# A change to a kernel

A Trainium2 kernel in Tile for eight cores. Each change is traced through the code before it is run; then its result is given, and at the end why.

## The inputs

From the reference program:

~~~python
D_MODEL = 2048
BATCH = 1
SEQ = 1024
DEPTH = 1
GRID_W = 64
CTX_LEN = 256
N_MOD = 6
ATT_HEADS = 8
ATT_HEAD_DIM = 64
ATT_V_DIM = 2 * ATT_HEAD_DIM
QK_WIDTH = ATT_HEADS * 2 * ATT_HEAD_DIM
ATT_WIDTH = ATT_HEADS * ATT_V_DIM
Q_BLOCK = 128
ROPE_BASE = 10000.0
AXIS_ROT = ATT_HEAD_DIM // 2
POOL_WINDOWS = (2, 4, 8, 16)
POOL_GROUPS = len(POOL_WINDOWS)
POOL_WIDTH = D_MODEL // 4
POOL_GROUP_DIM = POOL_WIDTH // POOL_GROUPS
CONV_WIDTH = D_MODEL // 4
CONV_K = 3
MIX_WIDTH = ATT_WIDTH + POOL_WIDTH + CONV_WIDTH
IN_WIDTH = 2 * QK_WIDTH + ATT_WIDTH + POOL_WIDTH + 3 * CONV_WIDTH
SPLIT_POINTS = (QK_WIDTH, 2 * QK_WIDTH, 2 * QK_WIDTH + ATT_WIDTH,
                2 * QK_WIDTH + ATT_WIDTH + POOL_WIDTH,
                2 * QK_WIDTH + ATT_WIDTH + POOL_WIDTH + CONV_WIDTH,
                2 * QK_WIDTH + ATT_WIDTH + POOL_WIDTH + 2 * CONV_WIDTH)
N_EXPERTS = 16
EXPERT_FF = 1024
CAP_FACTOR = 2
EPS = 1e-6
kernel_name = 'hybrid_parallel_group_dit_block'
def setup_float32(seed: int = 0) -> dict:
    key = jax.random.key(0)
    ks = jax.random.split(key, 24)
    nrm = lambda k, s: jax.random.normal(k, s, jnp.float32)
    D, L = D_MODEL, DEPTH
    return {
        'x': nrm(ks[0], (BATCH, SEQ, D)),
        'c': nrm(ks[1], (BATCH, D)),
        'ctx': nrm(ks[2], (BATCH, CTX_LEN, D)),
        'c_ctx': nrm(ks[3], (D,)),
        'w_ada': nrm(ks[4], (L, D, N_MOD * D)) * (0.5 * D ** -0.5),
        'b_ada': nrm(ks[5], (L, N_MOD * D)) * 0.02,
        'norm1_g': 1.0 + 0.02 * nrm(ks[6], (L, D)),
        'norm2_g': 1.0 + 0.02 * nrm(ks[7], (L, D)),
        'w_in': nrm(ks[8], (L, D, IN_WIDTH)) * D ** -0.5,
        'w_out': nrm(ks[9], (L, MIX_WIDTH, D)) * MIX_WIDTH ** -0.5,
        'lambda_q1': 0.1 * nrm(ks[10], (L, ATT_HEAD_DIM)),
        'lambda_k1': 0.1 * nrm(ks[11], (L, ATT_HEAD_DIM)),
        'lambda_q2': 0.1 * nrm(ks[12], (L, ATT_HEAD_DIM)),
        'lambda_k2': 0.1 * nrm(ks[13], (L, ATT_HEAD_DIM)),
        'subln_g': 1.0 + 0.02 * nrm(ks[14], (L, ATT_V_DIM)),
        'pool_w': nrm(ks[15], (L, POOL_GROUPS, POOL_GROUP_DIM, POOL_GROUP_DIM)) * POOL_GROUP_DIM ** -0.5,
        'pool_scale': 1.0 + 0.1 * nrm(ks[16], (L, POOL_WIDTH)),
        'conv_w': nrm(ks[17], (L, CONV_K, CONV_WIDTH)) * CONV_K ** -0.5,
        'w_router': nrm(ks[18], (L, D, N_EXPERTS)) * D ** -0.5,
        'w_gate': nrm(ks[19], (L, N_EXPERTS, D, EXPERT_FF)) * D ** -0.5,
        'w_up': nrm(ks[20], (L, N_EXPERTS, D, EXPERT_FF)) * D ** -0.5,
        'w_down': nrm(ks[21], (L, N_EXPERTS, EXPERT_FF, D)) * EXPERT_FF ** -0.5,
        'final_g': 1.0 + 0.02 * nrm(ks[22], (D,)),
    }
def setup_float32(seed=0):
    import zlib
    import numpy as np
    out = dict(_drawn_inputs(seed))
    spreads = {}
    factors = {'norm1_g': 6.595,
     'norm2_g': 28.19,
     'lambda_q1': 200.0,
     'lambda_k1': 2.9,
     'lambda_q2': 47.152,
     'lambda_k2': 25.696,
     'subln_g': 174.259,
     'pool_scale': 22.465,
     'final_g': 22.914,
     'ctx': 2.851,
     'c_ctx': 4.211}
    for name, (base, spread) in spreads.items():
        noise = np.random.default_rng([zlib.crc32(name.encode()), seed]).standard_normal(out[name].shape)
        drawn = base * np.exp(spread * noise) if base else spread * noise
        out[name] = __import__('jax').numpy.asarray(drawn.astype(out[name].dtype))
    for name, factor in factors.items():
        out[name] = (out[name] * factor).astype(out[name].dtype)
    return out
def setup_inputs():
    return {k: jnp.asarray(v).astype(jnp.bfloat16) for k, v in setup_float32(0).items()}
~~~

## The kernel

This version passes the check below. Parts that the changes do not touch are left out, as marked.

~~~python
import numpy as np
import concourse.bass as bass
from concourse import mybir
from concourse.replica_groups import get_cc_xor_peer_info
BF = mybir.dt.bfloat16
F16 = mybir.dt.float16
F32 = mybir.dt.float32
U32 = mybir.dt.uint32
ACT = mybir.ActivationFunctionType
ALU = mybir.AluOpType
AX = mybir.AxisListType
ALL = ("core_a", "core_b", "hbm")
G8 = [list(range(8))]
MIXS = 1.0 / 32.0
HS = 1.0 / 64.0
EPS = 1e-6
# ... lines 17 to 69 left out
def kernel(tc, ins, outs):
    nc = tc.nc
    mm = nc.tensor.matmul
    tr = nc.tensor.transpose
    act = nc.scalar.activation
    V = nc.vector
    P = nc.gpsimd
# ... lines 77 to 88 left out
    def coll(*sends):
        outs_ = [o for o, _, _ in sends]
        with tc.collective(replica_groups=G8, shared_outs=outs_, sems=len(sends)) as cc:
            incs = []
            for sem, (o, i, kw) in zip(cc.sems, sends):
                incs.append(cc.remote_dma_broadcast_einops(o, i, remote_sem=sem, **kw))
            for sem, inc, (o, _, _) in zip(cc.sems, incs, sends):
                cc.wait_inc(sem, inc, acquire=[o])
            return list(cc.triggers)
    def behind(dma, *insts):
        for i in insts:
            tc.add_manual_dep(dma.ins, i.ins.name, mybir.DependencyInfo(
                mybir.DependencyClass.Sync, mybir.DependencyReason.DATA), reason="load order")
    def order(a, b):
        tc.add_manual_dep(a.ins, b.ins.name, mybir.DependencyInfo(
            mybir.DependencyClass.NoSync, mybir.DependencyReason.DATA), reason="issue order")
    pid = nc.sync.partition_id()
    from contextlib import ExitStack
    with ExitStack() as es:
        per = es.enter_context(tc.sbuf_pool(name="per", bufs=1))
        arena = es.enter_context(tc.sbuf_pool(name="arena", bufs=1))
        dr = es.enter_context(tc.tile_pool(name="dr", bufs=1, space=bass.MemoryType.DRAM))
        def at(kb, shape, dt, name):
            return arena.tile(shape, dt, name=name, offset=int(kb * 1024))
        import itertools
        uid = itertools.count()
        def stile(slot, name):
            return at(8 * slot, [128, 4096], BF, name)
        wslot = [9, 10, 11, 12, 13, 14, 0, 1]
        dma = nc.sync.dma_start
        xmy = per.tile([128, 2048], BF, name="xmy")
        dma(out=xmy[:], in_=ins["x"][0])
        ctxmy = at(168, [32, 2048], BF, "ctxmy")
        dma(out=ctxmy[:], in_=ins["ctx"][0])
        cvec = per.tile([32, 128], BF, name="cvec")
        dma(out=cvec[0:16, :], in_=ins["c"][0].rearrange("(k p) -> k p", p=128))
        dma(out=cvec[16:32, :], in_=ins["c_ctx"].rearrange("(k p) -> k p", p=128))
        f16c = per.tile([128, 7, 128], F16, name="f16c")
        dma(out=f16c[:], in_=f16_d[:, :, :])
        id16 = f16c[:, 0, :]
        ones16 = f16c[:, 6, :]
        wada = ins["w_ada"][0].rearrange("(k p) (j c) -> p k j c", p=128, j=6)
        ada = {}
        def load_ada(j):
            t = stile(9 + j, f"ada{j}")
            v = t[:].rearrange("p (k c) -> p k c", k=16)
            d = dma(out=v, in_=wada[:, :, j, bass.ds(pid * 256, 256)])
# ... lines 136 to 139 left out
        vecs = per.tile([128, 128], BF, name="vecs")
        dma(out=vecs[0:96, :], in_=ins["b_ada"][0].rearrange("(k p) -> k p", p=128))
        dma(out=vecs[96:112, :], in_=ins["norm1_g"][0].rearrange("(k p) -> k p", p=128))
        dma(out=vecs[112:128, :], in_=ins["norm2_g"][0].rearrange("(k p) -> k p", p=128))
        f32c = per.tile([128, 2, 128], F32, name="f32c")
        dma(out=f32c[:], in_=f32_d[:, :, :])
        id32 = f32c[:, 0, :]
        win = ins["w_in"][0].rearrange("(k p) c -> p k c", p=128)
        wqk = at(48, [128, 16, 256], BF, "wqk")
        wvpc = at(56, [128, 16, 448], BF, "wvpc")
        lamv = per.tile([1, 4, 64], BF, name="lamv")
        sublng = per.tile([128, 128], BF, name="sublng")
        csT = at(120, [128, 2, 1024], F32, "csT")
        band = per.tile([128, 5, 128], F16, name="band")
# ... lines 154 to 160 stand in the diff
        fgs = per.tile([128, 256], F32, name="fgs")
        def load_rest(first):
            ds = [dma(out=wvpc[:, :, 0:128], in_=win[:, :, bass.ds(pid * 128 + 2048, 128)]),
                  dma(out=csT[:], in_=cs_d[:, :, :]),
                  dma(out=wvpc[:, :, 128:256], in_=win[:, :, bass.ds((pid // 2) * 128 + 3072, 128)])]
            for i in range(3):
                ds.append(dma(out=wvpc[:, :, 256 + 64 * i:320 + 64 * i],
                              in_=win[:, :, bass.ds(pid * 64 + 3584 + 512 * i, 64)]))
            for i, nme in enumerate(("lambda_q1", "lambda_k1", "lambda_q2", "lambda_k2")):
                ds.append(dma(out=lamv[:, i, :], in_=ins[nme][:, :]))
            ds.append(dma(out=sublng[:], in_=ins["subln_g"][:, :].to_broadcast([128, 128])))
            ds.append(dma(out=band[:], in_=band_d[bass.ds(pid, 1), :, :, :].rearrange("o p b t -> p (o b) t")))
            ds.append(dma(out=poolw[:], in_=ins["pool_w"][0, 0]))
# ... lines 174 to 181 stand in the diff
                ds.append(load_ada(j))
            ds.append(dma(out=finalg[:], in_=ins["final_g"][:].unsqueeze(0)[:, bass.ds(pid * 256, 256)].to_broadcast([128, 256])))
            for d in ds:
# ... lines 185 to 191 stand in the diff
        Ka = [at(136.5 + 2.5 * m, [65, 1280], F16, f"Ka{m}") for m in range(2)]
        VP = at(141.5, [128, 10, 260], F16, "VP")
        nlam = per.tile([128, 1], F32, name="nlam")
        gsub = per.tile([128, 128], F32, name="gsub")
        ps1 = tc.psum_pool(name="ps1", bufs=8)
# ... lines 197 to 204 left out
        junk2 = at(152, [32, 2048], BF, "junk2")
        warm = per.tile([1, 2], F32, name="warm")
        V.memset(warm[:], 1.0)
        act(warm[:, 1:2], warm[:, 0:1], ACT.Square)
        V.memset(ss[:], 1.0)
        act(junk[:], xmy[:, 0:1024], ACT.Square, accum_out=ss[:, 0:1])
        V.scalar_tensor_tensor(xt0j[:], xmy[:, 1024:2048], 1.0, xmy[:, 1024:2048], ALU.mult, ALU.mult,
                               accum_out=ss[:, 2:3])
        V.tensor_tensor(ss[:, 0:1], ss[:, 0:1], ss[:, 2:3], ALU.add)
# ... lines 214 to 216 left out
        V.tensor_scalar(rs[:], ss[:, 0:1], 1.0 / 2048, EPS, ALU.mult, ALU.add)
        P.tensor_tensor(rs[:], rs[:], mhalf[:, 0:1], ALU.pow)
        act(junk2[:], ctxmy[:], ACT.Square, accum_out=ssc[:])
        V.tensor_scalar(rc_[:], ssc[:], 1.0 / 2048, EPS, ALU.mult, ALU.add)
        P.tensor_tensor(rc_[:], rc_[:], mhalf[0:32, 0:1], ALU.pow)
        csil = per.tile([32, 128], F16, name="csil")
        act(csil[:], cvec[:], ACT.Silu)
        pt = acc((128, 32), F16)
        tr(pt[:], csil[:], id16[0:32, 0:32])
        scT = per.tile([128, 32], F16, name="scT")
        V.tensor_copy(scT[:], pt[:])
# ... lines 228 to 232 left out
        for h in range(4):
            hs_ = slice(h * 512, (h + 1) * 512)
            V.tensor_scalar(xh[:, hs_], xmy[:, hs_], rs[:, 0:1], None, ALU.mult)
            act(ch[:, hs_], ctxmy[:, hs_], ACT.Copy, scale=rc_[:])
            pt = acc((128, 4, 160), F16)
            for k in range(4):
                kk = h * 4 + k
                ti = tr(pt[:, k, 0:128], xh[:, kk * 128:(kk + 1) * 128], id16)
# ... lines 241 to 257 left out
        pt = acc((128, 128), F32)
        order(tr(pt[:], vecf[:], id32), ti)
        vT = per.tile([128, 128], F32, name="vT")
# ... lines 261 to 265 left out
        with tc.collective(replica_groups=G8, shared_outs=[t[:] for t in xT] + [M01[:]], sems=5) as cc:
# ... lines 267 to 272 left out
            nm01 = cc.remote_dma_broadcast_einops(M01[:], m01[:], remote_sem=cc.sems[4], repeat="R p f -> S p R f")
# ... lines 274 to 288 left out
        v3 = lambda ap: ap.rearrange("p (r k) -> p r k", k=2)
# ... lines 290 to 316 left out
        def values(i):
            pv = acc((128, 128))
            for k in range(16):
                a = cT[:, k, i * 128:(i + 1) * 128] if i < 2 else xT[k // 4][:, i - 2, k % 4, 0:128]
                mm(pv[:], a, wvpc[:, k, 0:128], start=(k == 0), stop=(k == 15))
            act(VP[:, i, 0:128], pv[:], ACT.Copy)
        idb = per.tile([128, 128], BF, name="idb")
        V.tensor_copy(idb[:], id16)
# ... lines 325 to 328 left out
        for dst, off, src, sc in ((Ks, 256, pk, 1.0), (Qs, 0, pq, 0.125)):
            for th in range(2):
                raw16 = at((160, 161)[th], [128, 512], F16, f"rah{off}{th}")
                act(raw16[:], src[th][:], ACT.Copy, scale=sc)
# ... lines 333 to 335 left out
                mm(psw[:], swap16[:], raw16[:], start=True, stop=True)
# ... lines 337 to 340 left out
                (P if th == 0 else V).tensor_tensor(dst[:, off + th * 512:off + (th + 1) * 512], t1[:], t2[:], ALU.add)
        wpT = at(152, [128, 16, 128], BF, "wpT")
        def fold(h):
            pt = acc((128, 4, 128), BF)
            for k in range(4):
                tr(pt[:, k, :], wvpc[:, 4 * h + k, 128:256], idb[:])
            act(wpT[:, 4 * h:4 * h + 4, :], pt[:], ACT.Copy)
        def folded(h):
            pf = acc((128, 8, 64))
            for k in range(8):
                mm(pf[:, k, :], wpT[:, 8 * h + k, :], poolw[:], start=True, stop=True)
# ... lines 352 to 359 left out
        psA = tc.psum_pool(name="psA", bufs=2, reuse_waits="tile")
        ppA = psA.__enter__()
        def one(shape, dt=F32):
            return ppA.tile(list(shape), dt, name="sB", tag="sB")
        cvf = at(120, [128, 8, 192], F32, "cvf")
        nm = per.tile([128, 2, 8], F32, name="nm")
        def score_rows(i):
# ... lines 367 to 373 stand in the diff
            for m in range(2):
                pr = one([1, 512])
                for i in range(4):
                    tr(pr[:, i * 128:(i + 1) * 128], nm[:, m, qh * 4 + i:qh * 4 + i + 1], id32)
                act(Qa[m][64:65, qh * 512:(qh + 1) * 512], pr[:], ACT.Copy)
        pTs = {}
        def exp_unit(qh, m, k0, n, tile):
# ... lines 381 to 386 left out
            for a in range(n):
                mm(tile[:, a * 512:(a + 1) * 512], Ka[m][:, (k0 + a) * 128:(k0 + a + 1) * 128],
                   Qa[m][:, qh * 512:(qh + 1) * 512], start=True, stop=True)
            t, a0 = pTs[qh, m][k0]
            act(t[:, a0:a0 + n, :].rearrange("p a b -> p (a b)"), tile[:, 0:n * 512], ACT.Exp)
        onesb3 = per.tile([3, 128], BF, name="onesb3")
# ... lines 393 to 419 stand in the diff
            for k in range(16):
                mm(pv[:], xT[k // 4][:, i, k % 4, 0:128], wvpc[:, k, 192:448], start=(k == 0), stop=(k == 15))
            act(VP[:, 2 + i, 130:194], pv[:, 0:64], ACT.Copy)
            act(cvf[:, i, :], pv[:, 64:256], ACT.Copy)
            if i < 7:
                score_rows(i + 1)
            if i == 2:
                lp = per.tile([1, 2, 64], F32, name="lp")
                lv = lamv[:].rearrange("o (a b) c -> o a b c", a=2)
                order(V.tensor_tensor(lp[:], lv[:, :, 0, :], lv[:, :, 1, :], ALU.mult), lastr)
                ls = per.tile([1, 2], F32, name="ls")
                V.tensor_reduce(ls[:], lp[:], AX.X, ALU.add)
# ... lines 432 to 434 left out
                V.tensor_scalar(l1[:], l1[:], -(0.8 - 0.6), None, ALU.add)
# ... lines 436 to 438 left out
                pnl = one((128, 1))
                mm(pnl[:], ones1[:], l1[:], start=True, stop=True)
                V.tensor_copy(nlam[:], pnl[:])
                order(V.tensor_scalar(gsub[:], sublng[:], 0.8 * MIXS, None, ALU.mult), lastr)
# ... lines 443 to 449 stand in the diff
                max_rows(0)
            if i == 7:
# ... lines 452 to 457 stand in the diff
            seq = [(i, (0 if 0 < j < 7 else (1 if j == 0 else 2)) if i == j else (3 if i == j - 1 else 4))
                   for i in (j - 1, j, j + 1) if 0 <= i < 8]
            for n, (i, b) in enumerate(seq):
                mm(py[:, j, :], band[:, b, :], VP[:, 2 + i, 130:194], start=(n == 0), stop=(n == len(seq) - 1))
        run_units(8, 10)
        V.scalar_tensor_tensor(yc[:, :, 0:64], py[:], MIXS, pscale[:].unsqueeze(1).to_broadcast([128, 8, 64]),
# ... lines 464 to 468 left out
        for j in range(3):
            P.tensor_tensor(zj[:, j], z[:], convw[:, j, :].unsqueeze(1).to_broadcast([128, 8, 64]), ALU.mult)
        pcv = one((128, 8, 64))
        for i in range(8):
            seq = [(2, 0, i), (0, 1, i), (4, 2, i)]
            if i > 0:
                seq.append((3, 0, i - 1))
            if i < 7:
                seq.append((5, 2, i + 1))
            for n, (c, j, s) in enumerate(seq):
                mm(pcv[:, i, :], f16c[:, c, :], zj[:, j, s, :], start=(n == 0), stop=(n == len(seq) - 1))
        V.scalar_tensor_tensor(yc[:, :, 64:128], pcv[:], MIXS, cvf[:, :, 0:64], ALU.mult, ALU.mult)
        pt = one((128, 8, 128), F16)
        for i in range(8):
# ... lines 483 to 496 stand in the diff
        S2h = per.tile([128, 16], F16, name="S2h")
        V.tensor_copy(S2h[:], S2[:])
        wo = ins["w_out"][0]
        wot = []
        for i in range(4):
            t = stile(wslot[i], f"wo{i}")
            v = t[:].rearrange("p (k c) -> p k c", k=2)
            for b, base in enumerate((1024, 1536)):
                dwo = nc.sync.dma_start(out=v[64 * b:64 * b + 64],
                                  in_=wo[base + 128 * i:base + 128 * i + 128, :].rearrange("(k p) c -> p k c", p=64))
                behind(dwo, mkr)
            wot.append(v)
        for i in range(4):
# ... lines 510 to 512 left out
            wot.append(v)
        mixT0 = at(70, [128, 1024], F16, "mixT0")
        ahs = {}
        def attend(qh, new, fill=lambda: None):
            tv = at(120, [128, 4, 128], F32, f"tv{qh}")
            atn = at((122, 126)[qh], [128, 4, 128], F32, f"at{qh}")
            ah = at(124 + qh, [128, 4, 128], F16, f"ah{qh}")
            for j2 in range(2):
                jp = slice(2 * j2, 2 * j2 + 2)
                for m in range(2):
                    pT = pTs[qh, m]
                    po = new([128, 2, 129])
                    for j in range(2):
                        jj = j2 * 2 + j
                        for kt in range(10):
                            mm(po[:, j, :], pT[kt][0][:, pT[kt][1], jj * 128:(jj + 1) * 128], VP[:, kt, 0:129],
                               start=(kt == 0), stop=(kt == 9))
                    fill()
                    r = per.tile([128, 2], F32, name="r", bufs=2)
                    V.reciprocal(r[:], po[:, :, 128])
                    if m == 0:
                        V.tensor_scalar(r[:], r[:], ATS, None, ALU.mult)
                    else:
                        V.tensor_scalar(r[:], r[:], nlam[:], None, ALU.mult)
                    for j in range(2):
                        jj = j2 * 2 + j
                        if m == 0:
                            V.tensor_scalar(tv[:, jj, :], po[:, j, 0:128], r[:, j:j + 1], None, ALU.mult)
                        else:
                            V.scalar_tensor_tensor(atn[:, jj, :], po[:, j, 0:128], r[:, j:j + 1], tv[:, jj, :],
                                                   ALU.mult, ALU.add)
                V.tensor_scalar(atn[:, jp], atn[:, jp], float(2.0 ** 40), -float(2.0 ** 40), ALU.min, ALU.max)
                sv = per.tile([128, 2], F32, name="sv", bufs=2)
                for j in range(2):
                    V.scalar_tensor_tensor(tv[:, 2 * j2 + j, :], atn[:, 2 * j2 + j, :], 1.0, atn[:, 2 * j2 + j, :],
                                           ALU.mult, ALU.mult, accum_out=sv[:, j:j + 1])
                ok = per.tile([128, 2], F32, name="ok", bufs=2)
                V.tensor_scalar(ok[:], sv[:], float(2.0 ** 64), None, ALU.is_lt)
                V.tensor_scalar(sv[:], sv[:], 1.0 / 128, EPS * ATS * ATS, ALU.mult, ALU.add)
                P.tensor_tensor(sv[:], sv[:], mhalf[:, 0:2], ALU.pow)
                V.tensor_tensor(sv[:], sv[:], ok[:], ALU.mult)
                for j in range(2):
                    jj = j2 * 2 + j
                    V.scalar_tensor_tensor(ah[:, jj, :], atn[:, jj, :], sv[:, j:j + 1], gsub[:], ALU.mult, ALU.mult)
            ahs[qh] = ah
        def finish(qh, new):
            pt = new([128, 4, 128], F16)
            for j in range(4):
                tr(pt[:, j, :], ahs[qh][:, j, :], id16)
            act(mixT0[:, qh * 512:(qh + 1) * 512], pt[:].rearrange("p a b -> p (a b)"), ACT.Copy)
        more = iter(range(12, 16))
        def next_unit():
            u = next(more)
            run_units(u, u + 1)
        attend(0, one, next_unit)
        psA.__exit__(None, None, None)
        psB = tc.psum_pool(name="psB", bufs=2, reuse_waits="tile")
        ppB = psB.__enter__()
        flip = iter(range(1000))
# ... lines 572 to 589 stand in the diff
        tokrow = at(170, [128, 1024], F16, "tokrow")
        dma(out=tokrow[:], in_=tok_d[:, :].to_broadcast([128, 1024]))
        gi = iter(range(24))
        gu = {}
        dn = {}
        moe_loads = []
        def mtile():
            gn = next(gi)
            return stile(gslot[gn], f"moe{gn}")
        for e in range(2):
            for kq in range(4):
                for nme in ("w_gate", "w_up"):
                    v = mtile()[:].rearrange("p (k c) -> p k c", k=4)
                    moe_loads.append(dma(out=v, in_=ins[nme][0, e, kq * 512:(kq + 1) * 512, :].rearrange(
                        "(k p) c -> p k c", p=128)))
                    gu[e, kq, nme] = v
# ... lines 606 to 651 stand in the diff
        V.scalar_tensor_tensor(lg[:], pl[:], rs64[:], Bl[:], ALU.mult, ALU.add)
        nmx = per.tile([128, 1], F32, name="nmx")
        V.tensor_reduce(nmx[:], lg[:], AX.X, ALU.max, negate=True)
        aff = per.tile([128, 16], F32, name="aff")
        sume = per.tile([128, 1], F32, name="sume")
        act(aff[:], lg[:], ACT.Exp, bias=nmx[:], accum_out=sume[:])
# ... lines 658 to 663 stand in the diff
            d_ = slice(c0, c0 + cn)
            V.tensor_copy(a3[:, 0, d_], src[:])
            V.tensor_tensor(apf[:, 0, 0:cn], src[:], a3[:, 0, d_], ALU.subtract)
            V.tensor_copy(a3[:, 1, d_], apf[:, 0, 0:cn])
            V.tensor_tensor(apf[:, 1, 0:cn], apf[:, 0, 0:cn], a3[:, 1, d_], ALU.subtract)
            V.tensor_copy(a3[:, 2, d_], apf[:, 1, 0:cn])
        pr8 = ppB.tile([8, 3, 128], BF, name="po", tag="po")
        pa8 = ppB.tile([8, 3, 2, 128], BF, name="st", tag="st")
        for j in range(3):
            tr(pr8[:, j, :], a3[:, j, 16:17].to_broadcast([128, 8]), idb[:])
        ae = at(64, [8, 3, 3, 128], BF, "ae")
        act(ae[:, :, 2, :], pr8[:], ACT.Copy)
        for j in range(3):
            for e in range(2):
# ... lines 678 to 692 stand in the diff
        def acc3(shape=(128, 512), dt=F32):
            return ps3.tile(list(shape), dt, name="acc", tag="acc")
        rpv = rowp[:].rearrange("j r (e t) -> j r e t", e=3)
        rbc = at(144, [128, 2, 8, 128], F32, "rbc")
        afc = per.tile([128, 2, 8], F32, name="afc")
        iop = misc[:, 128:129]
        for e in range(2):
# ... lines 700 to 706 stand in the diff
            if e == 0:
                pac = acc3((128, 2, 8))
                for e2 in range(2):
                    for r in range(8):
                        mm(pac[:, e2, r:r + 1], rpv[:, r, e2, :], onesb3[:, 0:1], start=True, stop=True)
                V.tensor_copy(afc[:], pac[:])
        prs = [acc3((128, 4, 128)) for _ in range(2)]
        for h in range(2):
            mm(prs[h][:], onesb3[:], rpv[:, 4 * h:4 * h + 4, 2, :], start=True, stop=True)
        rbr = at(0, [128, 1024], F32, "rbr")
        for h in range(2):
            act(rbr[:, h * 512:(h + 1) * 512], prs[h][:].rearrange("p r t -> p (r t)"), ACT.Copy)
        oh = at(64, [128, 2, 1024], F16, "oh")
        gsel = per.tile([128, 2], F32, name="gsel")
        rsel = per.tile([128, 2], F32, name="rsel")
        dgs = []
        idx2 = per.tile([128, 2, 2], F32, name="idx2")
# ... lines 724 to 729 stand in the diff
                g = at((4, 6, 8, 10)[jt % 4], [128, 8, 128], F16, f"cmpg{e}{jt}")
                sc = afc[:, e, jt:jt + 1]
                E = V
                new = []
                if jt > 0:
                    new.append(E.tensor_scalar(g[:, 0:jt, :], rbc[:, e, 0:jt, :], sc, None, ALU.is_lt))
# ... lines 736 to 741 stand in the diff
            rk = at((14, 168)[e], [128, 1024], F16, f"rk{e}")
            for b in range(2):
                tj = at(12, [128, 1024], F16, f"tj{next(uid)}")
                V.scalar_tensor_tensor(tj[:, 0:512], prk[b][:], iop, tokrow[:, b * 512:(b + 1) * 512], ALU.is_equal,
                                       ALU.mult, accum_out=idx2[:, e, b:b + 1])
# ... lines 747 to 761 stand in the diff
            V.scalar_tensor_tensor(tj[:], rk[:], iop, rbr[:], ALU.is_equal, ALU.mult, accum_out=rsel[:, e:e + 1])
            dg = per.tile([128, 128], F16, name="dg", bufs=2)
            V.tensor_scalar(dg[:], id16, rsel[:, e:e + 1], None, ALU.mult)
            dgs.append(dg)
# ... lines 766 to 772 stand in the diff
        rank1 = rank(1)
        for e in range(2):
            xgT = at(120 + 4 * e, [128, 16, 128], F16, f"xgT{e}")
            for h in range(4):
                pt = acc3((128, 4, 128))
                for k in range(4):
                    kk = h * 4 + k
                    mm(pt[:, k, :], xg[e][:, kk // 8, (kk % 8) * 128:(kk % 8 + 1) * 128], dgs[e][:], start=True, stop=True)
                for k in range(4):
                    kk = h * 4 + k
                    if k % 2:
                        act(xgT[:, kk, :], pt[:, k, :], ACT.Identity, scale=G2[:, kk:kk + 1], bias=S2[:, kk:kk + 1])
                    else:
                        V.tensor_scalar(xgT[:, kk, :], pt[:, k, :], G2[:, kk:kk + 1], S2[:, kk:kk + 1], ALU.mult, ALU.add)
            pg = [acc3() for _ in range(2)]
            pu = [acc3() for _ in range(2)]
            for k in range(16):
                for b in range(2):
                    mm(pg[b][:], xgT[:, k, :], gu[e, k // 4, "w_gate"][:, k % 4, b * 512:(b + 1) * 512],
                       start=(k == 0), stop=(k == 15))
                for b in range(2):
                    mm(pu[b][:], xgT[:, k, :], gu[e, k // 4, "w_up"][:, k % 4, b * 512:(b + 1) * 512],
                       start=(k == 0), stop=(k == 15))
                if e == 0 and k < 9:
                    next(rank1, None)
            if e == 0:
                xr = at(68, [128, 8, 256], F16, "xr")
                oha = [at((16, 104)[a], [128, 8, 1024], F16, f"oha{a}") for a in range(2)]
                trigx = coll((xr[:], xs[:].rearrange("p (c f) -> p c f", c=8), dict(rearrange="R p S f -> S p R f")),
                             (oha[0][:], oh[:, 0, :], dict(repeat="R p f -> S p R f")))
                for e_ in range(2):
                    for fq in range(4):
                        v = mtile()[:].rearrange("p (k c) -> p k c", k=2)
                        moe_loads.append(dma(out=v, in_=ins["w_down"][0, e_, fq * 256:(fq + 1) * 256, :].rearrange(
                            "(k p) c -> p k c", p=128)))
                        dn[e_, fq] = v
                mk3 = P.memset(mark[:], 0.0)
                order(mk3, trigx[-1])
                order(mk3, gats[-1])
                for d in moe_loads[15:]:
                    behind(d, mk3)
            hs = at((132, 152)[e], [128, 1024], F16, f"hs{e}")
            for b in range(2):
                sg = at(160 + 2 * b, [128, 512], F32, f"sg{e}{b}")
                sgi = act(sg[:], pg[b][:], ACT.Silu)
                V.scalar_tensor_tensor(hs[:, b * 512:(b + 1) * 512], pu[b][:], HS, sg[:], ALU.mult, ALU.mult)
            pt = acc3((128, 8, 128), F16)
            for f in range(8):
                tr(pt[:, f, :], hs[:, f * 128:(f + 1) * 128], id16)
            hT = at((134, 156)[e], [128, 8, 128], F16, f"hT{e}")
            V.tensor_copy(hT[:], pt[:])
            hTs.append(hT)
        def down(e):
            hT = hTs[e]
            pd = [acc3() for _ in range(4)]
            for f in range(8):
                for c in range(4):
                    mm(pd[c][:], hT[:, f, :], dn[e, f // 2][:, f % 2, c * 512:(c + 1) * 512],
                       start=(f == 0), stop=(f == 7))
# ... lines 832 to 838 stand in the diff
        with tc.collective(replica_groups=G8, shared_outs=[t[:] for t in got], sems=3) as cc:
            def send(i, src, **kw):
                return cc.remote_dma_broadcast_einops(got[i][:], src, remote_sem=cc.sems[i], **kw)
            def recv(i, n):
                cc.wait_inc(cc.sems[i], n, acquire=[got[i][:]])
            n1 = send(1, oh[:, 1, :], repeat="R p f -> S p R f")
            n0 = send(0, down(0)[:], rearrange="R p S f -> S p R f")
            recv(1, n1)
            recv(0, n0)
            n2 = send(2, down(1)[:], rearrange="R p S f -> S p R f")
# ... lines 849 to 851 left out
        order(sqi, sgi)
        ags = [at((0, 72, 136, 56)[q], [128, 8, 258], F32, f"ag{q}") for q in range(4)]
        for q in range(4):
            P.memset(ags[q][:], 0.0)
        def to_first(q, fo):
            for arm in tc.SwitchCoreId([mybir.EngineType.Pool], n=128):
                rank = arm.logical % 8
                peer = get_cc_xor_peer_info(arm.logical, rank, node_id_4=arm.node_id_4)
                cc.remote_dma(ags[q][:, rank, :], fo[:], remote_sem=cc.sems[q], pid=peer.peer_pid,
# ... lines 861 to 867 left out
        def seq(i):
            eng = i.ins.engine
            if eng in last:
                order(i, last[eng])
            last[eng] = i
            return i
        def smm(*a, **k):
            seq(mm(*a, **k))
        def scatter(q, e):
# ... lines 877 to 879 left out
            if e == 0:
                smm(pz[:], id16, xr[:, 2 * q:2 * q + 2, :], start=True, stop=False)
# ... lines 882 to 886 left out
        def total(q):
# ... lines 888 to 891 left out
            jk = at(124 + q % 2, [128, 512], BF, f"jk{next(uid)}")
# ... lines 893 to 925 left out
~~~

## The check

Each version is built for the chip and then run in the instruction-level simulator with its race detector on. The run must end, and the outputs must be finite and agree with the reference within bounds. A version can fail by a data race, a semaphore race, a deadlock, NaN or inf, wrong values, a read of memory that it has not written, or a refusal by the build. The simulator fills memory that was never written with NaN and refuses most reads of bytes that still belong to an earlier tile. Tile gives a tile its slot at its first write; tiles of one tag take their slots in the order in which the code first writes them, while other ready work may be reordered; a deadlock over slots is found when the kernel is built.

## Change 1, to the kernel above

~~~diff
--- before.py
+++ after.py
@@ -154,7 +154,7 @@
         poolw = per.tile([128, 64], BF, name="poolw")
         pscale = per.tile([128, 64], BF, name="pscale")
         convw = per.tile([128, 3, 64], BF, name="convw")
-        brow = per.tile([1, 2, 256], BF, name="brow")
+        brow = per.tile([1, 256], BF, name="brow")
         wr = per.tile([128, 16, 16], BF, name="wr")
         misc = per.tile([128, 130], F32, name="misc")
         finalg = at(151, [128, 256], BF, "finalg")
@@ -174,8 +174,7 @@
             ds.append(dma(out=pscale[:], in_=ins["pool_scale"][:, :].to_broadcast([128, 64])))
             ds.append(dma(out=convw[:], in_=ins["conv_w"][:, :, :].to_broadcast([128, 3, 64])))
             bada = ins["b_ada"][:, :].rearrange("o (j c) -> o j c", j=6)
-            ds.append(dma(out=brow[:, 0, :], in_=bada[:, 2, bass.ds(pid * 256, 256)]))
-            ds.append(dma(out=brow[:, 1, :], in_=bada[:, 5, bass.ds(pid * 256, 256)]))
+            ds.append(dma(out=brow[:], in_=bada[:, 5, bass.ds(pid * 256, 256)]))
             ds.append(dma(out=wr[:], in_=ins["w_router"][0].rearrange("(k p) e -> p k e", p=128)))
             ds.append(dma(out=misc[:], in_=misc_d[:, :]))
             for j in range(2, 6):
@@ -185,7 +184,7 @@
                 behind(d, first)
         G2 = per.tile([128, 16], F32, name="G2")
         S2 = per.tile([128, 16], F32, name="S2")
-        MR = per.tile([128, 8, 2, 256], F16, name="MR")
+        MR = per.tile([128, 8, 256], F16, name="MR")
         Qs = at(128, [128, 1024], F16, "Qs")
         Ks = at(130, [128, 1280], F16, "Ks")
         Qa = [at(132.5 + 2 * m, [65, 1024], F16, f"Qa{m}") for m in range(2)]
@@ -367,7 +366,7 @@
             for m in range(2):
                 s = ppA.tile([128, 1536], F32, name="sA", tag="sA")
                 for c0, cn in ((0, 512), (512, 512), (1024, 256)):
-                    mm(s[:, c0:c0 + cn], Qs[m * 64:(m + 1) * 64, i * 128:(i + 1) * 128],
+                    mm(s[:, c0:c0 + cn], Qp[m * 64:(m + 1) * 64, i * 128:(i + 1) * 128],
                        Ks[m * 64:(m + 1) * 64, c0:c0 + cn], start=True, stop=True)
                 V.tensor_reduce(nm[:, m, i:i + 1], s[:, 0:1280], AX.X, ALU.max, negate=True)
         def max_rows(qh):
@@ -393,27 +392,31 @@
         V.memset(onesb3[:], 1.0)
         onesb = onesb3[0:1, :]
         def mod_rest():
-            mrow = per.tile([128, 2, 256], F16, name="mrow")
-            for a, j in enumerate((2, 5)):
+            mrow = per.tile([128, 256], F16, name="mrow")
+            for j in (5,):
                 pr = one((128, 256))
                 for k in range(16):
                     mm(pr[:], scT[:, k:k + 1].to_broadcast([128, 128]), ada[j][:, k, :], start=(k == 0), stop=False)
-                mm(pr[:], onesb[:], brow[:, a, :], start=False, stop=True)
-                act(mrow[:, a, :], pr[:], ACT.Copy)
-            pm2 = one((128, 4))
-            for a, j in enumerate((3, 4)):
+                mm(pr[:], onesb[:], brow[:], start=False, stop=True)
+                act(mrow[:], pr[:], ACT.Copy)
+            pm2 = one((128, 6))
+            for a, j in enumerate((2, 3, 4)):
                 for kk in range(2):
                     for k in range(16):
                         mm(pm2[:, a * 2 + kk:a * 2 + kk + 1], ada[j][:, k, kk * 128:(kk + 1) * 128], scT[:, k:k + 1],
                            start=(k == 0), stop=(k == 15))
-            m34 = per.tile([128, 4], F32, name="m34")
+            m34 = per.tile([128, 6], F32, name="m34")
             V.tensor_copy(m34[:], pm2[:])
-            M34 = per.tile([128, 8, 4], F32, name="M34")
+            M34 = per.tile([128, 8, 6], F32, name="M34")
             return mrow, m34, M34
         units = [(qh, m, g * 3, 3 if g < 3 else 1) for qh in range(2) for m in range(2) for g in range(4)]
         def run_units(lo, hi):
             for u in units[lo:hi]:
                 exp_unit(*u, ppA.tile([128, 1536], F32, name="sA", tag="sA"))
+        Qp = at(149, [128, 1024], F16, "Qp")
+        qv = Qs[:].rearrange("p (r h t) -> p h r t", r=8, h=2)
+        V.tensor_copy(Qp[:].rearrange("p (h r t) -> p h r t", h=2, r=8), qv)
+        xmyT = per.tile([128, 16, 128], BF, name="xmyT")
         score_rows(0)
         for i in range(8):
             pv = one((128, 256))
@@ -443,7 +446,7 @@
             if i == 1:
                 for m in range(2):
                     V.tensor_copy(Ka[m][0:64, :], Ks[m * 64:(m + 1) * 64, :])
-                    V.tensor_copy(Qa[m][0:64, :], Qs[m * 64:(m + 1) * 64, :])
+                    V.tensor_copy(Qa[m][0:64, :], Qp[m * 64:(m + 1) * 64, :])
                     V.memset(Ka[m][64:65, :], 1.0)
             if i == 3:
                 mrow, m34, M34 = mod_rest()
@@ -452,6 +455,11 @@
                 max_rows(1)
             if i >= 4:
                 run_units(2 * (i - 4), 2 * (i - 4) + 2)
+                pt = one((128, 4, 128), BF)
+                for k in range(4):
+                    kk = 4 * (i - 4) + k
+                    tr(pt[:, k, :], xmy[:, kk * 128:(kk + 1) * 128], idb[:])
+                V.tensor_copy(xmyT[:, 4 * (i - 4):4 * (i - 4) + 4, :], pt[:])
         yc = at(56, [128, 8, 128], F16, "yc")
         py = one((128, 8, 64))
         for j in range(8):
@@ -483,14 +491,18 @@
             tr(pt[:, i, :], yc[:, i, :], id16)
         mixT1 = at(126, [128, 1024], F16, "mixT1")
         V.tensor_copy(mixT1[:].rearrange("p (i t) -> p i t", i=8), pt[:])
-        mixR = [at((149, 147)[a], [128, 8, 128], F16, f"mixR{a}") for a in range(2)]
+        mixR1 = at(147, [128, 8, 128], F16, "mixR1")
+        mixH = [at(149 + h, [128, 8, 64], F16, f"mixH{h}") for h in range(2)]
         mkw = dict(rearrange="R p (S t) -> S p R t")
         coll((M34[:], m34[:], dict(repeat="R p f -> S p R f")),
-             (MR[:], mrow[:], dict(repeat="R p a f -> S p R a f")),
-             (mixR[1][:], mixT1[:], mkw))
-        M3v = M34[:].rearrange("p r (j kk) -> p r j kk", j=2)
-        V.tensor_tensor(v3(S2[:]), M3v[:, :, 0, :], v3(vT[:, 48:64]), ALU.add)
-        V.tensor_tensor(v3(G2[:]), M3v[:, :, 1, :], v3(vT[:, 64:80]), ALU.add)
+             (MR[:], mrow[:], dict(repeat="R p f -> S p R f")),
+             (mixR1[:], mixT1[:], mkw))
+        M3v = M34[:].rearrange("p r (j kk) -> p r j kk", j=3)
+        MRc = per.tile([128, 16], F32, name="MRc")
+        V.tensor_tensor(v3(MRc[:]), M3v[:, :, 0, :], v3(vT[:, 32:48]), ALU.add)
+        V.tensor_scalar(MRc[:], MRc[:], HS / MIXS, None, ALU.mult)
+        V.tensor_tensor(v3(S2[:]), M3v[:, :, 1, :], v3(vT[:, 48:64]), ALU.add)
+        V.tensor_tensor(v3(G2[:]), M3v[:, :, 2, :], v3(vT[:, 64:80]), ALU.add)
         V.scalar_tensor_tensor(G2[:], G2[:], 1.0, vT[:, 112:128], ALU.add, ALU.mult)
         wrG = per.tile([128, 16, 16], F16, name="wrG")
         V.tensor_tensor(wrG[:], wr[:], G2[:].unsqueeze(2).to_broadcast([128, 16, 16]), ALU.mult)
@@ -572,18 +584,29 @@
         def oneB(sh, dt=F32):
             tag = ("po", "st")[next(flip) % 2]
             return ppB.tile(list(sh), dt, name=tag, tag=tag)
-        pw = [ppB.tile([128, 512], F32, name=f"pw{c}", tag="pw", bufs=4) for c in range(4)]
-        todo = [(i, k, c) for i in range(4) for k in range(2) for c in range(4)]
-        def fill(n=4):
-            for i, k, c in todo[0:n]:
-                mm(pw[c][:], mixR[1][:, 2 * i + k, :], wot[i][:, k, c * 512:(c + 1) * 512],
-                   start=(i == 0 and k == 0), stop=False)
+        pw = [ppB.tile([128, 4, 128], F32, name=f"pw{c}", tag="pw", bufs=4) for c in range(4)]
+        todo = [(ct, i, k) for ct in range(16) for i in range(4) for k in range(2)]
+        def fill(n):
+            for ct, i, k in todo[0:n]:
+                mm(pw[ct // 4][:, ct % 4, :], wot[i][:, k, ct * 128:(ct + 1) * 128], mixR1[:, 2 * i + k, :],
+                   start=(ct % 4 == 0 and i == 0 and k == 0), stop=False)
             del todo[0:n]
-        attend(1, oneB, fill)
-        finish(0, oneB)
-        fill(32)
-        finish(1, oneB)
-        trigs0 = coll((mixR[0][:], mixT0[:], mkw))
+        def swap_half(h):
+            finish(h, oneB)
+            return coll((mixH[h][:], mixT0[:, h * 512:(h + 1) * 512], mkw))
+        def att_half(h, c):
+            for j in range(4):
+                ct = 4 * c + j
+                for i in range(4):
+                    for k in range(2):
+                        mm(pw[c][:, j, h * 64:(h + 1) * 64], wot[4 + i][:, k, ct * 128:(ct + 1) * 128],
+                           mixH[h][:, 2 * i + k, :], start=False, stop=(h == 1 and j == 3 and i == 3 and k == 1))
+        steps = iter((lambda: fill(12), lambda: (swap_half(0), fill(8)), lambda: fill(8), lambda: fill(8)))
+        attend(1, oneB, lambda: next(steps)())
+        fill(128)
+        trigs0 = swap_half(1)
+        for c in range(4):
+            att_half(0, c)
         mk0 = P.memset(mark[:], 0.0)
         order(mk0, trigs0[-1])
         gslot = [2, 3, 4, 7, 19, 20] + wslot[0:4] + [5, 6] + wslot[4:6] + [4, 7] + wslot[0:2] + wslot[6:8] + wslot[2:4] + [5, 6]
@@ -606,46 +629,28 @@
         for d in moe_loads[6:9]:
             behind(d, mk0)
         xs = at(128, [128, 2048], F16, "xs")
-        xrT = at(140, [128, 16, 128], F16, "xrT")
-        ssq = per.tile([128, 4], F32, name="ssq")
+        xsT = at(140, [128, 16, 128], F16, "xsT")
+        sqT = at(136, [128, 16, 128], BF, "sqT")
         pB = ppB.tile([128, 16], F32, name="st", tag="st")
         for k in range(16):
             mm(pB[:], S2h[:, k:k + 1].to_broadcast([128, 128]), wr[:, k, :], start=(k == 0), stop=(k == 15))
         Bl = per.tile([128, 16], F32, name="Bl")
         act(Bl[:], pB[:], ACT.Copy)
         pl = ppB.tile([128, 16], F32, name="po", tag="po")
-        def flip_in(c):
-            pt = ppB.tile([128, 4, 128], F16, name="st", tag="st")
-            for k in range(4):
-                kk = c * 4 + k
-                tr(pt[:, k, :], xs[:, kk * 128:(kk + 1) * 128], id16)
-            act(xrT[:, c * 4:c * 4 + 4, :], pt[:], ACT.Copy)
-        def logits(c):
-            for k in range(4):
-                kk = c * 4 + k
-                mm(pl[:], xrT[:, kk, :], wrG[:, kk, :], start=(kk == 0), stop=(kk == 15))
+        pss = ppB.tile([128, 1], F32, name="st", tag="st")
         for c in range(4):
-            cs_ = slice(c * 512, (c + 1) * 512)
-            for i in range(4):
-                for k in range(2):
-                    mm(pw[c][:], mixR[0][:, 2 * i + k, :], wot[4 + i][:, k, cs_], start=False,
-                       stop=(i == 3 and k == 1))
-            mx = at(136 + 2 * (c % 2), [128, 512], F32, f"mx{next(uid)}")
-            V.scalar_tensor_tensor(mx[:].rearrange("p (a b) -> p a b", a=2), pw[c][:].rearrange("p (a b) -> p a b", a=2),
-                                   HS / MIXS, MR[:, 2 * c:2 * c + 2, 0, :], ALU.mult, ALU.mult)
-            V.tensor_tensor(xs[:, cs_], mx[:], xmy[:, cs_], ALU.add)
-            jk = at(132 + c % 2, [128, 512], BF, f"jk{next(uid)}")
-            act(jk[:], xs[:, cs_], ACT.Square, accum_out=ssq[:, c:c + 1])
-            if c >= 1:
-                flip_in(c - 1)
-            if c >= 2:
-                logits(c - 2)
-        flip_in(3)
-        logits(2)
-        logits(3)
+            att_half(1, c)
+            for j in range(4):
+                ct = 4 * c + j
+                V.scalar_tensor_tensor(xsT[:, ct, :], pw[c][:, j, :], MRc[:, ct:ct + 1], xmyT[:, ct, :],
+                                       ALU.mult, ALU.add)
+            lsq = act(sqT[:, 4 * c:4 * c + 4, :], xsT[:, 4 * c:4 * c + 4, :], ACT.Square)
+        for ct in range(16):
+            mm(pl[:], xsT[:, ct, :], wrG[:, ct, :], start=(ct == 0), stop=(ct == 15))
+        for ct in range(16):
+            mm(pss[:], sqT[:, ct, :], ones16[:, 0:1], start=(ct == 0), stop=(ct == 15))
         rs2 = per.tile([128, 1], F32, name="rs2")
-        V.tensor_reduce(rs2[:], ssq[:], AX.X, ALU.add)
-        V.tensor_scalar(rs2[:], rs2[:], 1.0 / 2048, EPS * HS * HS, ALU.mult, ALU.add)
+        V.tensor_scalar(rs2[:], pss[:], 1.0 / 2048, EPS * HS * HS, ALU.mult, ALU.add)
         P.tensor_tensor(rs2[:], rs2[:], mhalf[:, 0:1], ALU.pow)
         rs64 = rs2
         lg = per.tile([128, 16], F32, name="lg")
@@ -658,6 +663,11 @@
         V.reciprocal(sume[:], sume[:])
         V.tensor_scalar(aff[:], aff[:], sume[:], None, ALU.mult)
         dbg("dbg_aff", aff[:], F32)
+        for c in range(4):
+            pt = ppB.tile([128, 4, 128], F16, name=f"xp{c}", tag="pw", bufs=4)
+            for j in range(4):
+                tr(pt[:, j, :], xsT[:, 4 * c + j, :], id16)
+            order(act(xs[:, c * 512:(c + 1) * 512], pt[:].rearrange("p a b -> p (a b)"), ACT.Copy), lsq)
         apf = per.tile([128, 2, 16], F32, name="apf")
         a3 = per.tile([128, 3, 17], BF, name="a3")
         for src, c0, cn in ((rs2, 16, 1), (aff, 0, 16)):
@@ -678,15 +688,13 @@
                 tr(pa8[:, j, e, :], a3[:, j, 0:16].rearrange("p (s e) -> p e s", e=2)[:, e, :], idb[:])
         lastc = V.tensor_copy(ae[:, :, 0:2, :], pa8[:])
         rowp = at(120, [3, 8, 384], BF, "rowp")
-        halls = [dr.tile([8, 128, 1024], F16, name=f"hall{h}") for h in range(2)]
+        hall = dr.tile([8, 128, 2048], F16, name="hall")
         hkw = dict(repeat="R p f -> S R p f")
-        trigs = coll((halls[0][:], xs[:, 0:1024], hkw),
-                     (rowp[:], ae[:].rearrange("s j e t -> s j (e t)"), dict(rearrange="R S j f -> S j R f")),
-                     (halls[1][:], xs[:, 1024:2048], hkw))
+        trigs = coll((rowp[:], ae[:].rearrange("s j e t -> s j (e t)"), dict(rearrange="R S j f -> S j R f")),
+                     (hall[:], xs[:], hkw))
         mk = P.memset(mark[:], 0.0)
         order(mk, trigs[-1])
-        for d in moe_loads[9:11]:
-            behind(d, mk)
+        behind(moe_loads[9], mk)
         order(V.tensor_scalar(fgs[:], finalg[:], 1.0 / 32, None, ALU.mult), lastc)
         psB.__exit__(None, None, None)
         ps3 = es.enter_context(tc.psum_pool(name="ps3", bufs=8, reuse_waits="tile"))
@@ -700,7 +708,7 @@
             for h in range(2):
                 pb = acc3((128, 4, 128))
                 mm(pb[:], onesb3[:], rpv[:, 4 * h:4 * h + 4, e, :], start=True, stop=True)
-                if h == 0:
+                if h == 0 or e == 1:
                     act(rbc[:, e, 4 * h:4 * h + 4, :], pb[:], ACT.Copy)
                 else:
                     V.tensor_copy(rbc[:, e, 4 * h:4 * h + 4, :], pb[:])
@@ -724,6 +732,7 @@
         idxu = per.tile([128, 2], U32, name="idxu")
         xg = []
         gats = []
+        lasts = []
         def rank(e):
             prk = [acc3() for _ in range(2)]
             for jt in ((1, 0, 2, 3, 4, 5, 7, 6) if e == 0 else range(8)):
@@ -736,6 +745,9 @@
                 if jt < 7:
                     new.append(E.tensor_scalar(g[:, jt + 1:8, :], rbc[:, e, jt + 1:8, :], sc, None, ALU.is_le))
                 new.append(V.scalar_tensor_tensor(g[:, jt, :], misc[:, 0:128], sc, rbc[:, e, jt, :], ALU.mult, ALU.is_ge))
+                if e == 1:
+                    for x in new:
+                        order(x, lasts[0])
                 for b in range(2):
                     mm(prk[b][:], ones16, g[:, 4 * b:4 * b + 4, :], start=(jt == (1 - e)), stop=(jt == (6 + e)))
                 yield
@@ -747,15 +759,14 @@
                 act(rk[:, b * 512:(b + 1) * 512], prk[b][:], ACT.Copy)
             idxi = V.tensor_tensor(idxu[:, e:e + 1], idx2[:, e, 0:1], idx2[:, e, 1:2], ALU.add)
             g_ = at((140, 136)[e], [128, 2, 1024], F16, f"xg{e}")
-            for h in range(2):
-                gat = P.indirect_dma_start(out=g_[:, h, :], out_offset=None,
-                                           in_=halls[h][:].rearrange("r p f -> (r p) f"),
-                                           in_offset=bass.IndirectOffsetOnAxis(ap=idxu[:, e:e + 1], axis=0))
+            gat = P.indirect_dma_start(out=g_[:].rearrange("p h f -> p (h f)"), out_offset=None,
+                                       in_=hall[:].rearrange("r p f -> (r p) f"),
+                                       in_offset=bass.IndirectOffsetOnAxis(ap=idxu[:, e:e + 1], axis=0))
             gats.append(gat)
             if e == 0:
                 mk2 = P.memset(mark[:], 0.0)
                 order(mk2, gat)
-                for d in moe_loads[11:15]:
+                for d in moe_loads[10:15]:
                     behind(d, mk2)
             xg.append(g_)
             tj = at(12, [128, 1024], F16, f"tj{next(uid)}")
@@ -766,7 +777,8 @@
             tj = at(12, [128, 1024], F16, f"tj{next(uid)}")
             V.scalar_tensor_tensor(tj[:], rk[:], iop, rbc[:, e].rearrange("p r t -> p (r t)"),
                                    ALU.is_equal, ALU.mult, accum_out=gsel[:, e:e + 1])
-            V.tensor_scalar(oh[:, e, :], rk[:], iop, None, ALU.is_equal)
+            lastv = V.tensor_scalar(oh[:, e, :], rk[:], iop, None, ALU.is_equal)
+            lasts.append(lastv)
         list(rank(0))
         ys = []
         hTs = []
@@ -832,7 +844,7 @@
             y = at(128 + 4 * e, [128, 8, 256], F16, f"ys{e}")
             for c in range(4):
                 V.scalar_tensor_tensor(y[:, 2 * c:2 * c + 2, :], pd[c][:].rearrange("p (a b) -> p a b", a=2),
-                                       gsel[:, e:e + 1], MR[:, 2 * c:2 * c + 2, 1, :], ALU.mult, ALU.mult)
+                                       gsel[:, e:e + 1], MR[:, 2 * c:2 * c + 2, :], ALU.mult, ALU.mult)
             return y
         yr = [at(32 + 4 * e, [128, 8, 256], F16, f"yr{e}") for e in range(2)]
         got = [yr[0], oha[1], yr[1]]
~~~

### Trace

1. Hunks in order.
   - `brow` becomes [1,256] with one DMA, and `MR` becomes [128,8,256].
   - `score_rows` and `Qa` read a new `Qp` (arena 149 KB).
   - `mod_rest` makes gate 2 as columns, so `pm2`, `m34` and `M34` widen to 6.
   - A new `xmyT` is filled by transposes through tag `sB` at i = 4..7.
   - `mixR[0]` becomes `mixH[0..1]` (149, 150 KB), and `MRc` is new.
   - `pw` is transposed to [128,4,128], with `fill`, `swap_half`, `att_half` and one more collective.
   - The router tail now uses `xsT` (140), `sqT` (136) and `pss`; `xs` comes back through `xp{c}` on tag `pw`.
   - One `hall` replaces two, so that collective has 2 semaphores instead of 3.
   - Gathers merge, load 10 moves from `mk` to `mk2`, and `lasts` orders rank 1 after rank 0.

2. Gate 2. `pm2` has columns a*2+kk for a over j = 2,3,4, so `M3v` with j=3 gives index 0 for the gate, 1 for shift and 2 for scale. `vecs` rows 0..95 hold `b_ada` as j*16+k, so j=2 is `vT[:,32:48]`, j=3 is 48:64 and j=4 is 64:80. All three match. Each column group in `pm2` runs its 16 matmuls to completion before the next `start`, so clearing the bank's bits harms nothing. `MRc` is multiplied by HS/MIXS = 0.5, the factor the old code applied. `brow[:]` is [1,256] against `onesb` [1,128], matching `pr`.

3. Query order. `Qs` token r*128+h*64+t goes to `Qp` column h*512+r*64+t. `score_rows(i)` takes columns i*128.. of `Qp`; `max_rows` puts `nm[..., i]` at the same columns of `Qa` row 64; rows 0..63 come from `Qp`. Scores and maxima therefore use one order. `mixT0[:, h*512:...]` is (S, t) with t=64, so `mkw` sends to core S its 64 tokens of half h, into `mixH[h]` [128,8,64]. `att_half` writes columns h*64..h*64+63, natural token order, agreeing with `mixR1`'s 128 tokens.

4. Place of `Qp`. It holds 2048 B, 149 to 151 KB. `VP` ends at 141.5 KB + 5200 B, about 146.6 KB, and `finalg` starts at 151. `mixH` comes there later, after `score_rows(7)` and the `Qa` copies. Whether an omitted tile lives there earlier is not printed.

5. PSUM accumulation in `pw`: does one group's `start` wipe another? Bank c holds ct = 4c..4c+3. Only `ct % 4 == 0 and i == 0 and k == 0` starts. For bank 0 the first matmul is ct=0, i=0, k=0: it clears the bank's bits over all four quadrants (M=128). ct=1's first matmul finds its columns' bits clear and overwrites; its second adds. The Trainium skill's PSUM page names this idiom: `first_mm` only on the first matmul in the bank, groups on disjoint columns. `att_half` adds later on columns whose bits are set. No second start occurs. Could another matmul of the bank be placed before the starter? Within one tile, the Tile page gives two TensorE instructions on one bank queue order, and the starter is the first of its bank in the code.

6. Counts of `fill`. `attend` calls `fill()` for j2 in 2, m in 2: four calls, and `steps` has four entries. They issue 12+8+8+8 = 36 of 128 matmuls, and `fill(128)` takes the other 92. Bank 3 is complete before `att_half(0, 3)`.

7. Tags in `psB`. `oneB` alternates: po_0 on `po`, po_1 on `st`, the half-0 `pt` on `po`, po_2 on `st`, po_3 on `po`, the half-1 `pt` on `st`. Then come `pB` (`st`), `pl` (`po`), `pss` (`st`), `pr8` (`po`), `pa8` (`st`). With two slots each, each reuse waits only for a tile whose reader comes earlier in the code. Tag `pw` has four slots: `xp0` follows `pw[0]`, whose last reader is the `xsT` update. Banks are 2+2+4 = 8. No waiting cycle forms.

8. Collective inside `attend(1)`. `swap_half(0)` needs `ahs[0]`, finished in `attend(0)`, and the bytes of `mixH[0]`, which `Qp`'s earlier readers free. Each core's send depends on nothing later than that point, so no core waits on another's later work. `mixT0` half 1 is written while half 0 is being sent; the bytes are disjoint. `trigs0` takes the list returned by `swap_half(1)`.

9. Router tail. `scalar_tensor_tensor` reads one PSUM tensor, `pw[c][:, j, :]`, with an SBUF scalar and `xmyT`; the PSUM page allows one PSUM input. The read follows all of `att_half(1, c)`, the last of which stops the bank, and same-bank accesses by two engines are serialized. `pl` contracts `xsT` against `wrG` over 16 chunks. `pss` contracts squares with `ones16[:,0:1]`, giving [128 tokens,1], replacing `ssq`. Rounding the squares to bf16 averages out over 2048 terms.

10. Scale of `xmyT`. The old code added `xmy` to a product scaled by HS, and `EPS * HS * HS` expects a scaled residual, while the load is unscaled. So an omitted line must scale `xmy`. If it came after the i = 4..7 transposes, `xmyT` would be 64 times too big. That line is left out and decides nothing here.

11. Space. `xmyT` adds 4096 B to `per`, `MR` gives back 4096 B, `brow` and `mrow` 512 B each; `MRc` and the wider `m34`/`M34` add 136 B. The pool shrinks.

12. Arena reuse. `sqT` 136..140 and `xsT` 140..144 land on `Ka` and `VP`, whose last reads precede in code. `xg[0]` at 140 comes after the `xp` transposes have read `xsT`; `xg[1]` at 136 after `pss`. `xs` is fully written by four ACT copies before `hall` is sent.

13. Gather. `hall` viewed as (r p) f has 1024 rows of 2048; the output is [128,2048], so `xg[e][:, kk // 8, ...]` reads the same features. `mk`'s single load and `moe_loads[10:15]`, `[15:]` leave none out.

14. `order(x, lasts[0])`. In `order(a, b)`, a follows b, as `order(mk0, trigs0[-1])` shows. `list(rank(0))` appends `lasts[0]` before rank 1's first `next`. Both are vector instructions and rank 0 needs nothing from rank 1, so no cycle. The `lsq` edge likewise runs forward on the scalar engine.

15. No fault follows from the printed lines. The riskiest new access is the shared-bank accumulation in `pw`, closed by `start=(ct % 4 == 0 and i == 0 and k == 0)`. What stays open is the omitted scaling of `xmy` and any omitted tile at 149 KB. The forecast is that the version passes; wrong values through `xmyT` would be the next candidate.

Verdict before the run: it passes the check (chance of passing: 77 in 100).

### Result

The version passed the check.

## Why change 1 passed

A near version deadlocked:

~~~text
concourse.bass_interp.DeadlockException: Deadlock detected!
Tile Qp_756 (needed by I-757, InstTensorCopy from kernel.py::418) is waiting for a slot of tag 'offset=153600 bytes=2048 bufs=1 align_bytes=32' of pool 'arena' (bufs=1); live tiles on the bytes of that tag's free slots: finalg_135.
Tile wo6_1356 (needed by I-1357, InstDMACopy from kernel.py::524) is waiting for a slot of tag 'offset=0 bytes=8192 bufs=1 align_bytes=32' of pool 'arena' (bufs=1); live tiles on the bytes of that tag's free slots: xT0_182.
[cut]
~~~

From that version to this one (the hunks that bear on the fault; 8 others are left out):

~~~diff
--- before.py
+++ after.py
@@ -414,5 +414,5 @@
             for u in units[lo:hi]:
                 exp_unit(*u, ppA.tile([128, 1536], F32, name="sA", tag="sA"))
-        Qp = at(150, [128, 1024], F16, "Qp")
+        Qp = at(149, [128, 1024], F16, "Qp")
         qv = Qs[:].rearrange("p (r h t) -> p h r t", r=8, h=2)
         V.tensor_copy(Qp[:].rearrange("p (h r t) -> p h r t", h=2, r=8), qv)
~~~

The tightest place is the arena slot of `Qp`. `Qp` is [128, 1024] F16, 2048 bytes per partition. `at(149, ...)` gives it 149 to 151 KB, ending exactly where `finalg = at(151, [128, 256], BF, "finalg")` begins (512 bytes).

The near version wrote `at(150, ...)`, which is 150 to 152 KB. The message's `offset=153600 bytes=2048` is 150 × 1024, and it names `finalg_135` as the live tile on those bytes.

`finalg` is loaded in `load_rest` and read by `order(V.tensor_scalar(fgs[:], finalg[:], ...), lastc)`. `lastc` is the copy out of `pa8`, after the router, hence after the scores and attention that read `Qp`. The first write of `Qp` thus waits for a release that waits on `Qp`. Rule, from the message and that code: a tile gets its bytes only once every live tile on them is released.

The second message line, `wo6` waiting for `xT0` at offset 0, is likely a consequence: the last printed reads of `xT0` are the loop's `mm(pv[:], xT[k // 4]...)` matmuls, and from i = 4 on their `pv` comes after the `pr` tiles of `max_rows(0)` on tag `sB`, which wait for the scores.

The 8 other hunks of the near diff are not printed, and no run with only the offset changed is shown. The printed hunk by itself takes `Qp` off the bytes of `finalg`, the tile that the message names. Tile found this while building, so nothing reached a chip.

The trace in hindsight. Step 4 decided it: `Qp` fills 149 to 151 KB and "`finalg` starts at 151". It gave the bytes but not why an overlap would deadlock, namely that `fgs` reads `finalg` only after `lastc`. Step 15 named the `pw` accumulation as riskiest, while the near version broke on the slot.



Step 12 leaves out that `sqT` (136 to 140 KB) also covers the end of `Qa[1]` (134.5 to 136.5 KB); its reads precede too.

Steps 4 and 10 rested on left-out lines. The pass settles an omitted tile at 149 KB and the scaling of `xmy` for this check.

To carry over. When a new tile is placed at a fixed arena offset, compute its end in bytes and compare it with every tile still live there; for one that overlaps, check whether its last reader depends on the new tile.
